# A change to a kernel

A Trainium2 kernel in raw Bass. Each change is traced through the code before it is run; then its result is given, and at the end why.

## The inputs

From the reference program:

~~~python
D_MODEL = 1024
BATCH = 1
SEQ = 256
DEPTH = 1
GRID_W = 64
CTX_LEN = 256
N_MOD = 6
EPS = 1e-6
MLA_HEADS = 4
MLA_Q_RANK = 256
MLA_KV_RANK = 128
MLA_NOPE = 128
MLA_ROPE = 64
MLA_V = 128
MLA_QK = MLA_NOPE + MLA_ROPE
ROPE_AXIS = MLA_ROPE // 2
ROPE_BASE = 10000.0
Q_BLOCK = 128
ML_HEADS = 4
ML_QK = 64
ML_V = 128
ML_CHUNK = 64
CONV_W = 3
FGATE_BIAS_LO = 3.0
FGATE_BIAS_HI = 6.0
MLA_COLS = MLA_Q_RANK + MLA_KV_RANK + MLA_ROPE
ML_COLS = 2 * ML_HEADS * ML_QK + 2 * ML_HEADS * ML_V + 4 * ML_HEADS
IN_COLS = MLA_COLS + ML_COLS
MIX_WIDTH = MLA_HEADS * MLA_V + ML_HEADS * ML_V
PEER_HEADS = 8
N_KEYS = 128
N_EXPERTS = N_KEYS * N_KEYS
PEER_DK = 256
PEER_DKH = PEER_DK // 2
PEER_TOPK = 16
PEER_BLOCK = 128
DEPTH_2 = 2
HEAD_DIM = 64
N_ATTN_HEADS = 8
ATTN_WIDTH = N_ATTN_HEADS * HEAD_DIM
DILATED_PATTERNS = ((128, 1), (512, 4), (2048, 16))
ROPE_THETA = 10000.0
NEG_INF = -1e30
N_DELTA_HEADS = 4
DELTA_DK = 128
DELTA_DV = 128
DELTA_K_WIDTH = N_DELTA_HEADS * DELTA_DK
def setup_inputs(seed=0):
    out = dict(first_inputs(seed))
    for name, value in second_inputs(seed + 1).items():
        if name != "x":
            out[name + "_2"] = value
    return out
def setup_inputs(seed=0):
    import zlib
    import numpy as np
    out = dict(_drawn_inputs(seed))
    spreads = {}
    factors = {'g_norm1': 8.0,
     'g_cq': 8.0,
     'g_ckv': 8.0,
     'g_qn': 8.0,
     'g_kn': 8.0,
     'b_igate': 64.0,
     'g_mlstm': 51.064,
     'g_norm2': 22.992,
     'ffn_conv_b_2': 26.751,
     'dn_norm_w_2': 8.0,
     'norm_pre_mix_2': 4.618,
     'norm_post_mix_2': 7.254,
     'norm_pre_ffn_2': 5.313,
     'norm_post_ffn_2': 7.549}
    for name, (base, spread) in spreads.items():
        noise = np.random.default_rng([zlib.crc32(name.encode()), seed]).standard_normal(out[name].shape)
        drawn = base * np.exp(spread * noise) if base else spread * noise
        out[name] = __import__('jax').numpy.asarray(drawn.astype(out[name].dtype))
    for name, factor in factors.items():
        out[name] = (out[name] * factor).astype(out[name].dtype)
    return out
~~~

## The kernel

This version passes the check below. Parts that the changes do not touch are left out, as marked.

~~~python
from contextlib import ExitStack
import numpy as np
import concourse.bass as bass
from concourse import mybir
F32 = mybir.dt.float32
U32 = mybir.dt.uint32
ALU = mybir.AluOpType
ACT = mybir.ActivationFunctionType
AX = mybir.AxisListType
P = 128
D = 1024
KT = D // P
SEQ, CTX = 256, 256
ALL = SEQ + CTX
EPS = 1e-6
NEG = -1e30
QR, KVR, ROPE, NOPE, VD, HEADS = 256, 128, 64, 128, 128, 4
QK = NOPE + ROPE
MLQK = 64
MLA_COLS = QR + KVR + ROPE
PH, NKEYS, TOPK = 8, 128, 16
PICKS = PH * TOPK
DEPTH = 2
AH, AD = 8, 64
# ... lines 25 to 27 left out
BATCHES = [(0, 0), (0, 1), (1, 0), (1, 1)]
PARTS = [(0, 0, 0, 1), (0, 0, 1, 2)] + [(u // 4, u % 4, 0, 2) for u in range(1, 8)]
FIRST = [128 * i + 32 * b + 16 * lo for i, b, lo, hi in PARTS]
WSLOTS = 4
WCOLS = 520
SLOT = KT * WCOLS
IDENT = 0
# ... lines 35 to 43 left out
BASE = NCONST
def constants():
# ... lines 46 to 62 left out
    count = np.zeros((SEQ, SEQ))
# ... lines 64 to 70 left out
    row, col = (t // 64).astype(f), (t % 64).astype(f)
# ... lines 72 to 78 left out
    for at, table in ((ROPE1, cos), (ROPE1 + 2 * ROPE, sin), (ROPE2, cos2), (ROPE2 + 2 * AD, sin2)):
# ... lines 80 to 90 left out
def program(nc, a, out):
    with ExitStack() as ctx:
        sems = {}
        def sem(name):
            if name not in sems:
                sems[name] = ctx.enter_context(nc.semaphore(name))
            return sems[name]
        X = ctx.enter_context(nc.sbuf_tensor("residual", [P, 2, D], F32))
        XT = ctx.enter_context(nc.sbuf_tensor("activations_T", [P, KT * ALL], F32))
# ... lines 100 to 104 left out
        PS = ctx.enter_context(nc.psum_tensor("psum", [P, 8, 512], F32))
        def v(at, *dims, of=AR, parts=P):
            n = int(np.prod(dims))
            assert at + n <= of.shape[-1], (at, dims)
            ap = of[0:parts, at:at + n]
            names = "abcd"[:len(dims)]
            if len(dims) == 1:
                return ap
            return ap.rearrange(f"p ({' '.join(names)}) -> p {' '.join(names)}", **dict(zip(names[1:], dims[1:])))
# ... lines 114 to 119 left out
        ident = v(IDENT, P)
# ... lines 121 to 126 left out
        MODB = v(BASE + 4096, 4, D)
# ... lines 128 to 130 left out
        R6 = R5 + 4416
        R7 = R6 + 3072
        R8 = R7 + 2048
# ... lines 134 to 140 stand in the diff
        MACC = v(R7, 2, 512)
        MACL = v(BASE + 3072, 2, 512)
        XTv = XT[:, :].rearrange("p (k t) -> p k t", k=KT)
# ... lines 144 to 148 left out
        VML = v(R9, 4, 512)
# ... lines 150 to 167 left out
        MMASK = v(R6, 4, ALL)
        TMP = [v(R5 + n * ALL, ALL) for n in range(3)] + [v(0, ALL, of=XT)]
        COMB = v(R5 + 2880, 2, ALL)
# ... lines 171 to 178 stand in the diff
        SCR = v(LEVEL, 4, NKEYS)
        CANDR = v(LEVEL, 2, 256)
# ... lines 181 to 186 left out
        SEL = v(LEVEL + 1248, 2, 2, TOPK)
        SUM2 = v(LEVEL + 1312, 2)
# ... lines 189 to 204 stand in the diff
            return PQT[:, b % 2, :, :] if (i, b) != (0, 0) else PQT00
        NW = v(BASE, 2, D)
        HN2 = v(R9, 2, D)
# ... lines 208 to 260 left out
        SS, MS, RS, HALF, MX, SM, RC, MN = (small(32) for _ in range(8))
# ... lines 262 to 265 left out
        LF, LT1, LT2, FCOL, BCOL, IG = (small(4, 8) for _ in range(6))
        FLO, DEN = small(4), small(4)
# ... lines 268 to 277 left out
        PICKW = v(3104, 2, PICKS, of=XT)
# ... lines 279 to 282 left out
        UNIT = PICKS // 4
        AHEAD = 214
        QAT = (60, 76, 92, 104)
# ... lines 286 to 328 left out
        PAIRS = AH // 2
        ATT_STEPS = PAIRS + 2
# ... lines 331 to 350 left out
        landed, count = [], [0] * WSLOTS
# ... lines 352 to 355 left out
        at = {}
# ... lines 357 to 359 left out
        d_full, d_free, a_full, a_free = sem("d_full"), sem("d_free"), sem("a_full"), sem("a_free")
        block = ctx.enter_context(nc.Block())
        @block.tensor
        def _(pe):
            mm, turn = nc.tensor.matmul, nc.tensor.transpose
            c = {"d": 0, "a": 0, "w": 0}
            def bank_d():
                c["d"] += 1
                if c["d"] > 4:
                    pe.wait_ge(d_free, c["d"] - 4)
                return PS[:, (c["d"] - 1) % 4, :]
            def bank_a():
                c["a"] += 1
                if c["a"] > 4:
                    pe.wait_ge(a_free, c["a"] - 4)
                return PS[:, 4 + (c["a"] - 1) % 4, :]
# ... lines 376 to 384 left out
            def modulation(lo, hi):
                for b in range(lo, hi):
                    w = weights(512)
                    o = bank_d()
                    for k in range(KT):
                        ins = mm(o, SILC[:, k, 0:1].to_broadcast([P, P]), w[:, k, :], start=k == 0, stop=k == KT - 1)
                    ins.then_inc(d_full, 1)
                    was_read("d")
# ... lines 393 to 538 left out
            def mla():
# ... lines 540 to 575 left out
            def gated(i, o):
                pe.wait_ge(sem("hml_gated"), i + 1)
                for h in range(HEADS):
                    ins = turn(o[:, h * P:(h + 1) * P], HML[:, i, h * VD:(h + 1) * VD], ident)
                ins.then_inc(a_full, 1)
            def output(bank, i, b, lo, hi):
                for k in range(lo, hi):
                    ins = mm(bank, MIXT[:, k, i * P:(i + 1) * P], wout[k // 4][:, k % 4, b * 512:(b + 1) * 512], start=k == 0, stop=k == KT - 1)
                return ins
            def h2_turned(i):
                pe.wait_ge(sem("h2_ready"), i + 1)
                for h in range(2):
                    o = bank_a()
                    for q in range(4):
                        ins = turn(o[:, q * P:(q + 1) * P], H2[i][:, (4 * h + q) * P:(4 * h + q + 1) * P], ident)
                    ins.then_inc(a_full, 1)
                at["h2t"] = c["a"]
            def queries(i, b):
# ... lines 594 to 609 left out
            def first_queries(hh):
# ... lines 611 to 619 left out
            def first_scores(hh):
                pe.wait_ge(sem("keys_first"), 16)
                pe.wait_ge(a_free, at["first_pqt", hh])
                o = bank_a()
                for q in range(2):
                    ins = mm(o[:, q * P:(q + 1) * P], PQT00[:, 2 * hh + q, :], KEYS00[:, 2 * hh + q, :], start=True, stop=True)
                ins.then_inc(a_full, 1)
                at["first_sc", hh] = c["a"]
            def scores(i, b):
                pe.wait_ge(sem("keys_in"), 16)
                pe.wait_ge(a_free, at["pqt"][i, b])
                keys = KEYS[:, 4 * b:4 * b + 4, :] if b else KEYS00
                o = bank_a()
                for q in range(4):
                    ins = mm(o[:, q * P:(q + 1) * P], queries_of(i, b)[:, q, :], keys[:, q, :], start=True, stop=True)
                ins.then_inc(a_full, 1)
                at["sc"][i, b] = c["a"]
            pe.wait_ge(sem("bcol_ready"), 1)
            pe.wait_ge(sem("mconv"), 4)
            def spread(hp):
                for hh in range(2):
                    for d in range(2):
                        h = d * 4 + 2 * hp + hh
                        o = bank_d()
# ... lines 644 to 664 stand in the diff
                    o = bank_a()
                    at["gated"] = c["a"]
                    gated(0, o)
                    outputs.append(bank_d())
                    output(outputs[1], 0, 1, 0, 4)
                    pe.wait_ge(a_free, at["gated"])
# ... lines 671 to 711 stand in the diff
            pe.wait_ge(a_free, at["gated"])
# ... lines 713 to 721 stand in the diff
            for b in range(4):
                coming[QAT[b] + 8] = lambda b=b: scores(1, b)
            def transposed(m, i, count):
                pe.wait_ge(sem("hn2_ready"), count)
                for h in range(2):
                    o = bank_a()
# ... lines 728 to 746 left out
            for i in range(2):
                o0, o1 = bank_d(), bank_d()
                for m in range(PICKS):
# ... lines 750 to 752 left out
                    if n == PICKS - 12:
                        at["h2_back"] = c["a"]
                    if n in added:
                        continue
                    j = summed[n]
# ... lines 758 to 765 stand in the diff
                m = following if L else first
                at["L"].append(m)
                def products(bank, half, k0, f0, tiles, moving):
                    for g in range(2):
                        e = slice((2 * half + g) * P, (2 * half + g + 1) * P)
# ... lines 771 to 805 left out
                step, turned = iter(range(ATT_STEPS)), []
# ... lines 807 to 1064 left out
                def gated(i):
                    pe.wait_ge(sem("do_gated"), 2 * L + i + 1)
                    o = bank_a()
                    for h in range(DH):
                        ins = turn(o[:, h * P:(h + 1) * P], TQ[:, 0, i, h * P:(h + 1) * P], ident)
                    ins.then_inc(a_full, 1)
                    return c["a"]
# ... lines 1072 to 1187 left out
        def _(sp):
# ... lines 1189 to 1234 left out
            for i in range(2):
                sp.wait_ge(sem("x_ready"), 4 * DEPTH + 3 + i)
                sp.dma_start(out[0, i * P:(i + 1) * P, :], X[:, i, :]).then_inc(sem("stored"), 16)
            sp.wait_ge(sem("stored"), 2 * 16)
        @block.gpsimd
        def _(pool):
            nc.gpsimd.memset(HALF[:, :], -0.5).then_inc(sem("half"), 1)
            pool.wait_ge(sem("half"), 1)
            norm = iter(range(1, 100))
            def rsqrt(n, lo=0):
                pool.wait_ge(sem("ms_ready"), next(norm))
                nc.gpsimd.tensor_tensor(RS[:, lo:n], MS[:, lo:n], HALF[:, lo:n], ALU.pow).then_inc(sem("rs_ready"), 1)
# ... lines 1247 to 1251 left out
            pool.dma_start(GOUT[:, :], a["g_mlstm"].to_broadcast([P, 512])).then_inc(sem("gout_in"), 16)
# ... lines 1253 to 1256 left out
            pool.dma_start(MMASK[:, :, :], a["mmask"].rearrange("p (a t) -> p a t", a=4)).then_inc(sem("mmask_in"), 16)
            pool.wait_ge(sem("ml_max"), 2)
            pool.dma_start(G2[:, :], a["g_norm2"].to_broadcast([P, D])).then_inc(sem("g2_in"), 16)
            pool.wait_ge(a_full, at["mla_s"][3])
# ... lines 1261 to 1278 stand in the diff
                if g == AHEAD - 30:
                    gains(0, "norm_pre_mix_2", 0)
                if g == AHEAD - 4:
                    rsqrt(1, 0)
# ... lines 1283 to 1294 stand in the diff
                    rsqrt(2, 1)
                pool.wait_ge(sem("hn2_ready"), 4 * L + 2)
# ... lines 1297 to 1317 left out
                pool.wait_ge(sem("x_ready"), 4 * L + 6)
# ... lines 1319 to 1335 left out
                    pool.wait_ge(sem("x_ready"), 4 * L + 8)
                    gains(1, "norm_post_mix_2", L + 1)
        @block.scalar
        def _(act):
            af = nc.scalar.activation
            c = {"a": 0}
            def full():
                c["a"] += 1
                act.wait_ge(a_full, c["a"])
                return PS[:, 4 + (c["a"] - 1) % 4, :]
# ... lines 1346 to 1350 left out
                ins.then_inc(sem("ss_ready"), 1)
# ... lines 1352 to 1356 left out
            ins.then_inc(sem("ss_ready"), 1)
# ... lines 1358 to 1377 left out
            ins.then_inc(sem("ss_ready"), 1)
# ... lines 1379 to 1425 left out
            af(LT1[:, :, :], LT1[:, :, :], ACT.Exp, scale=-1.0).then_inc(sem("lf_exp"), 1)
# ... lines 1427 to 1429 left out
            def mla():
                u = next(mla_step)
                if 1 <= u <= 8:
                    o = full()
                    act.copy(PT[:, (u - 1) % 2, :, :], o.rearrange("p (s q) -> p s q", s=4)).then_inc(a_free, 1)
                if u < 8:
                    o = full()
                    act.wait_ge(sem("mla_max"), u + 1)
                    af(EXPS[:, u % 2, :], o, ACT.Exp, bias=MX[:, u:u + 1], scale=float(QK) ** -0.5, accum_out=SM[:, u:u + 1]).then_inc(a_free, 1)
            mla()
            mla()
            def head_squares(i, hp, o):
                for hh in range(2):
# ... lines 1443 to 1445 left out
                    ins = af(HJUNK, o[:, hh * VD:(hh + 1) * VD], ACT.Square, accum_out=SS[:, 4 * i + h:4 * i + h + 1])
                ins.then_inc(a_free, 1)
                if hp:
                    act.drain().then_inc(sem("ss_ready"), 1)
            def gated(i):
# ... lines 1451 to 1456 stand in the diff
            def queries(i, b):
                o = full()
                act.copy(queries_of(i, b), o.rearrange("p (f t) -> p f t", f=4)).then_inc(a_free, 1)
            def scores(i, b):
                o = full()
                act.copy(SC[:, b, :, :], o.rearrange("p (c k) -> p c k", c=4)).then_inc(a_free, 1)
            def first_queries(hh):
                o = full()
                act.copy(PQT00[:, 2 * hh:2 * hh + 2, :], o[:, 0:2 * P].rearrange("p (f t) -> p f t", f=2)).then_inc(a_free, 1)
            def first_scores(hh):
                o = full()
                act.copy(SC[:, 0, 2 * hh:2 * hh + 2, :], o[:, 0:2 * P].rearrange("p (c k) -> p c k", c=2)).then_inc(a_free, 1)
            def pick_exp(k):
                i, b, lo, hi = PARTS[k]
                act.wait_ge(sem("best_ready"), k + 1)
                gw = GW[:, i, b * UNIT + lo * TOPK:b * UNIT + hi * TOPK]
                af(gw, gw, ACT.Exp).then_inc(sem("best_exp"), 1)
            def heads_mixed(i, hp):
# ... lines 1475 to 1489 stand in the diff
                        act.wait_ge(sem("x_ready" if h else "x_half"), 1)
                        e = slice(h * 512, h * 512 + 512)
# ... lines 1492 to 1512 stand in the diff
                    o = full()
                    act.copy(XTP[:, 4 * h:4 * h + 4, i * P:(i + 1) * P], o.rearrange("p (k t) -> p k t", k=4)).then_inc(a_free, 1)
            for n in range(2 * PICKS):
                i, m = n // PICKS, n % PICKS
# ... lines 1517 to 1523 stand in the diff
                    queries(1, QAT.index(n - ND))
                if n - ND - 8 in QAT:
                    b = QAT.index(n - ND - 8)
                    act.wait_ge(sem("eidx"), b + 2)
                    scores(1, b)
# ... lines 1529 to 1534 left out
                if n == AHEAD - 16:
                    act.wait_ge(sem("x_ready"), 3)
# ... lines 1537 to 1547 left out
                if j >= ND:
                    act.wait_ge(sem("v_used"), j - ND + 1)
                act.drain()
                act.mul(DIAG[:, j % ND, :], ident, PICKW[:, i, m:m + 1]).then_inc(sem("diag"), 1)
            for L in range(DEPTH):
                m = at["L"][L]
                def x_squares(i, count):
                    act.wait_ge(sem("x_ready"), count)
# ... lines 1556 to 1568 left out
                step = iter(range(ATT_STEPS))
# ... lines 1570 to 1686 left out
                    ins.then_inc(sem("ss_ready"), 1)
# ... lines 1688 to 1738 left out
                out_squares(0, 1, 2).then_inc(sem("ss_ready"), 1)
# ... lines 1740 to 1746 left out
                out_squares(1, 0, 4).then_inc(sem("ss_ready"), 1)
# ... lines 1748 to 1751 left out
        def _(dve):
            tt, ts, stt, ttr = nc.vector.tensor_tensor, nc.vector.tensor_scalar, nc.vector.scalar_tensor_tensor, nc.vector.tensor_tensor_reduce
            copy = nc.vector.tensor_copy
            c = {"d": 0, "norm": 0}
            def full():
                c["d"] += 1
                dve.wait_ge(d_full, c["d"])
                return PS[:, (c["d"] - 1) % 4, :]
            def mean_of(parts):
                c["norm"] += 1
                dve.wait_ge(sem("ss_ready"), c["norm"])
                for lo, hi, width in parts:
                    ins = ts(MS[:, lo:hi], SS[:, lo:hi], 1.0 / width, EPS, ALU.mult, ALU.add)
                ins.then_inc(sem("ms_ready"), 1)
# ... lines 1766 to 1770 left out
            def modulation(lo, hi):
                for b in range(lo, hi):
                    dst = MODB[:, b // 2 - 2, b % 2 * 512:b % 2 * 512 + 512]
                    o = full()
                    tt(dst, o, dst, ALU.add).then_inc(d_free, 1)
# ... lines 1776 to 1791 left out
            def all_of(steps):
                for _ in steps:
                    pass
# ... lines 1795 to 1905 left out
            def mla_probabilities():
                u = next(mla_early, None)
                if u is not None:
                    dve.wait_ge(a_free, at["mla_s"][u - 1])
                    nc.vector.reciprocal(RC[:, u - 1:u], SM[:, u - 1:u])
                    dve.drain()
                    ts(EXPS[:, (u - 1) % 2, :], EXPS[:, (u - 1) % 2, :], RC[:, u - 1:u], None, ALU.mult).then_inc(sem("mla_p"), 1)
            def mla():
# ... lines 1914 to 1926 left out
            ts(LT1[:, :, :], LT1[:, :, :], 1.0, None, ALU.add).then_inc(sem("lf_plus1"), 1)
# ... lines 1928 to 1930 left out
            tt(LF[:, :, :], LT2[:, :, :], LT1[:, :, :], ALU.subtract).then_inc(sem("lf_ready"), 1)
# ... lines 1932 to 1934 left out
            for d in range(2):
                o = full()
                copy(FCOL[:, :, 4 * d:4 * d + 4], o[:, 0:16].rearrange("p (j n) -> p j n", j=4)).then_inc(d_free, 1)
            dve.drain()
            tt(BCOL[:, :, :], IG[:, :, :], FCOL[:, :, :], ALU.subtract).then_inc(sem("bcol_ready"), 1)
            mla()
            def gate(i):
                dve.wait_ge(sem("rs_ready"), c["norm"])
                for h in range(HEADS):
                    e = slice(h * VD, (h + 1) * VD)
                    stt(HML[:, i, e], HML[:, i, e], RS[:, 4 * i + h:4 * i + h + 1], GOUT[:, e], ALU.mult, ALU.mult)
                dve.drain()
                tt(HML[:, i, :], HML[:, i, :], OML[:, i, :], ALU.mult).then_inc(sem("hml_gated"), 1)
            def h2_begin(i):
                tt(H2[i], X[:, i, :], MODB[:, 2, :], ALU.mult)
            def h2_end(i):
# ... lines 1951 to 2022 stand in the diff
                dve.drain()
                yield
# ... lines 2025 to 2038 left out
            def search(k):
# ... lines 2040 to 2085 left out
            def pre_norm(i, loads):
# ... lines 2087 to 2090 left out
                ts(HN2[:, i, :], HN2[:, i, :], RS[:, i:i + 1], None, ALU.mult).then_inc(sem("hn2_ready"), 1)
            def post_norm(i, weighted_by_gain):
                c["norm"] += 1
                dve.wait_ge(sem("ss_ready"), c["norm"])
                ts(MS[:, i:i + 1], SS[:, 16 + 2 * i:17 + 2 * i], 1.0 / D, EPS, ALU.mult, ALU.add)
                dve.drain()
                stt(MS[:, i:i + 1], SS[:, 17 + 2 * i:18 + 2 * i], 1.0 / D, MS[:, i:i + 1], ALU.mult, ALU.add).then_inc(sem("ms_ready"), 1)
                weighted_by_gain()
                dve.wait_ge(sem("rs_ready"), c["norm"])
                dve.drain()
                stt(X[:, i, :], MON[:, i, :], RS[:, i:i + 1], X[:, i, :], ALU.mult, ALU.add).then_inc(sem("x_ready"), 1)
                dve.drain()
            def gathered(i):
                dve.drain()
                for h in range(2):
                    e = slice(h * 512, (h + 1) * 512)
                    o = full()
                    tt(PROD[:, e], o, MODB[:, 3, e], ALU.mult).then_inc(d_free, 1)
                    dve.drain()
                    ins = tt(X[:, i, e], X[:, i, e], PROD[:, e], ALU.add)
                ins.then_inc(sem("x_ready"), 1)
# ... lines 2112 to 2118 stand in the diff
                if n in opened:
                    ts(ACC, row, w, None, ALU.mult).then_inc(sem("v_added"), 1)
                else:
                    stt(ACC, row, w, ACC, ALU.mult, ALU.add).then_inc(sem("v_added"), 1)
            def add_sum(i, half):
                e = slice(half * 512, half * 512 + 512)
                dve.drain()
# ... lines 2126 to 2135 stand in the diff
                if i == 0:
                    n = c["d"]
                    c["d"] += 4
                    dve.wait_ge(sem("h2_back"), 2)
# ... lines 2140 to 2146 left out
            for n in range(2 * PICKS):
                i, m = n // PICKS, n % PICKS
                u, r = n // UNIT, n % UNIT
                if n == 0:
                    coming = search(1)
                if n == 11:
                    coming = search(2)
                if u and r == 0:
                    coming = search(u + 2) if u < 7 else iter(())
# ... lines 2156 to 2165 stand in the diff
                    mean_of([(1, 2, D)])
                if n == 20:
                    h2_end(1)
                if n == PICKS + 26:
                    gathered(0)
                if n == AHEAD - 12:
                    dve.wait_ge(sem("nw_in0"), 16)
                    tt(HN2[:, 0, :], X[:, 0, :], NW[:, 0, :], ALU.mult)
                    mean_of([(0, 1, D)])
                if n == AHEAD - 4:
                    dve.wait_ge(sem("rs_ready"), c["norm"])
# ... lines 2177 to 2183 stand in the diff
                for half in range(2):
                    if n - half in CLOSED:
                        add_sum(CLOSED.index(n - half), half)
# ... lines 2187 to 2200 left out
            for L in range(DEPTH):
# ... lines 2202 to 2206 left out
                def quarter_sums(w, t1, t2, t4, done):
                    b11, b12, b21, b22 = (w[:, k:k + 4, f:f + 256] for k in (0, 4) for f in (0, 256))
                    tt(t1, b12, b11, ALU.subtract).then_inc(done, 1)
                    dve.drain()
                    yield
                    tt(b12, b22, b12, ALU.subtract).then_inc(done, 1)
                    tt(t2, b22, t1, ALU.subtract).then_inc(done, 1)
# ... lines 2214 to 2270 left out
                step, early = iter(range(ATT_STEPS)), iter(range(PAIRS))
# ... lines 2272 to 2283 left out
                def attend():
                    h = next(step)
                    if h < PAIRS:
                        n = 4 * h
                        for e in range(2):
                            o = full()
                            for i in range(2):
                                seg, m = slice(i * P, (1 + 2 * i) * P), n + 2 * e + i
                                ins = ttr(out=ETMP[:, h % 2, e, i:1 + 2 * i, :].rearrange("p s q -> p (s q)"), in0=o[:, seg], in1=v(DILM + i * P, (i + 1) * P),
                                          scale=float(AD) ** -0.5, scalar=-3e38, op0=ALU.add, op1=ALU.max, accum_out=MN[:, m:m + 1])
# ... lines 2294 to 2377 left out
                dve.wait_ge(sem("ss_ready"), c["norm"])
                ts(MS[:, 0:16], SS[:, 0:16], EPS, None, ALU.add).then_inc(sem("ms_ready"), 1)
# ... lines 2380 to 2634 left out
~~~

## The check

Each version is built for the chip and then run in the instruction-level simulator with its race detector on. The run must end, and the outputs must be finite and agree with the reference within bounds. A version can fail by a data race, a semaphore race, a deadlock, NaN or inf, wrong values, a read of memory that it has not written, or a refusal by the build. The simulator fills memory that was never written with NaN and refuses most reads of bytes that still belong to an earlier tile.

## Change 1, to the kernel above

~~~diff
--- before.py
+++ after.py
@@ -134,7 +134,7 @@
         R9 = R8 + 1536
         XC = v(R3, 2, D)
         G2 = v(R6, D)
-        KEYS = v(R9, 16, NKEYS)
+        KEYS = v(R8 - 512, 16, NKEYS)
         HN = v(BASE, 4, D)
         MROW = v(R7, 2 * D, parts=3)
         BROW = v(R9, 2 * D, parts=2)
@@ -171,8 +171,8 @@
         HML = v(R6 + 2048, 2, 512)
         MLPT = v(512, 2, 4, P, of=XT)
         MTMP = v(R6, 2, 512)
-        MIX1 = v(BASE, 2, 512)
-        H2 = [v(R6, D), v(BASE, D)]
+        MIX1 = [v(3584, 512, of=XT), v(R9 + 1536, 512)]
+        H2 = [v(R6, D), v(0, D, of=XT)]
         H2T = [v(BASE + 3072, KT, P), v(0, KT, P, of=XT)]
         XSQ = [v(BASE + 3072, D), v(BASE + 4096, D)]
         GW = v(ROPE1, 2, PICKS)
@@ -189,16 +189,19 @@
         assert LEVEL + 1314 <= NCONST
         YSQ0 = v(BASE + 3072, D)
         PROD = v(BASE + 6144, D)
-        DOTJ = [v(1024, D, of=XT), v(BASE + 4096, D)]
         SC = v(BASE + 8192, 4, 4, NKEYS)
         NU, NV = 5, 8
-        UROWS = [v(BASE + n, D) for n in (1024, 2048, 12288, 14336, 15360)]
-        VROWS = [v(BASE + n, D) for n in (20480, 17408, 13312, 16384, 18432, 19456, 10240, 11264)]
-        PQT = v(BASE + 21504, 2, 4, P)
+        UROWS = [v(BASE + n, D) for n in (1024, 2048, 12288, 15168, 4096)]
+        VROWS = [v(BASE + n, D) for n in (16704, 17728, 19776, 20800, 13312, 10240, 18752, 11264)]
+        PQT = v(R9, 2, 4, P)
         PQT00 = v(3072, 4, P, of=XT)
         KEYS00 = v(2048, 4, P, of=XT)
         ND = 4
-        DIAG = v(BASE + 22528, ND, P)
+        DIAG = v(R9 + 1024, ND, P)
+        def u_row(n):
+            return v(BASE, D) if n % NU == 4 and n < 19 else UROWS[n % NU]
+        def v_row(n):
+            return v(BASE + 9216, D) if n == 5 else v(1024, D, of=XT) if n == 7 else VROWS[n % NV]
         EIDX = IDX[:, 0, :].rearrange("p (i m) -> p i m", i=2)
         XTP = v(0, KT, SEQ, of=XT)
         def queries_of(i, b):
@@ -644,21 +647,41 @@
                         for j in range(4):
                             ins = turn(o[:, j * P:(j + 1) * P], BCOL[:, j, h:h + 1].to_broadcast([P, P]), ident)
                         ins.then_inc(d_full, 1)
-            spread(0)
-            for n, (i, hp) in enumerate(BATCHES):
-                mla()
+            def score_products(i, hp):
                 for hh in range(2):
                     p0 = hh * MLQK
                     o = bank_d()
                     mm(o, QF[p0:p0 + MLQK, hp, i * P:(i + 1) * P], KF[p0:p0 + MLQK, hp, :], start=True, stop=True).then_inc(d_full, 1)
+            def weights_turned(n):
+                for hh in range(2):
+                    pe.wait_ge(sem("ml_p"), 2 * n + hh + 1)
+                    o = bank_a()
+                    for s in range(4):
+                        ins = turn(o[:, s * P:(s + 1) * P], COMB[:, hh, s * P:(s + 1) * P], ident)
+                    ins.then_inc(a_full, 1)
+                at["comb", n] = c["a"]
+            def value_products(n, hp):
+                pe.wait_ge(a_free, at["comb", n])
+                o = bank_a()
+                for hh in range(2):
+                    h = 2 * hp + hh
+                    for s in range(4):
+                        ins = mm(o[:, hh * VD:(hh + 1) * VD], MLPT[:, hh, s, :], VML[:, s, h * VD:(h + 1) * VD], start=s == 0, stop=s == 3)
+                ins.then_inc(a_full, 1)
+            def h2_back(i, bank, ready):
+                for h in range(2):
+                    o = bank()
+                    for q in range(4):
+                        ins = turn(o[:, q * P:(q + 1) * P], H2T[i][:, 4 * h + q, :], ident)
+                    ins.then_inc(ready, 1)
+            spread(0)
+            for n, (i, hp) in enumerate(BATCHES[:3]):
+                mla()
+                score_products(i, hp)
                 if n < 2:
                     modulation_sum(10 + n)
-                if n == 3:
-                    h2_turned(0)
-                    first_queries(0)
-                if n != 2:
                     mla()
-                if n == 2:
+                else:
                     wout += [weights()[:, 0:4 * D].rearrange("p (k n) -> p k n", k=4) for half in range(2)]
                     outputs = [bank_d()]
                     output(outputs[0], 0, 0, 0, 4)
@@ -671,41 +694,33 @@
                     for b in range(2):
                         output(outputs[b], 0, b, 4, KT).then_inc(d_full, 1)
                     mla()
-                if n == 3:
-                    first_scores(0)
-                    outputs = [bank_d() for b in range(2)]
-                    pe.wait_ge(d_free, c["d"] - 2)
-                    output(outputs[0], 1, 0, 0, 4)
-                for hh in range(2):
-                    pe.wait_ge(sem("ml_p"), 2 * n + hh + 1)
-                    o = bank_a()
-                    for s in range(4):
-                        ins = turn(o[:, s * P:(s + 1) * P], COMB[:, hh, s * P:(s + 1) * P], ident)
-                    ins.then_inc(a_full, 1)
-                if n < 3:
-                    spread(BATCHES[n + 1][1])
-                else:
-                    output(outputs[1], 1, 1, 0, 2)
-                pe.wait_ge(a_free, c["a"])
-                o = bank_a()
-                for hh in range(2):
-                    h = 2 * hp + hh
-                    for s in range(4):
-                        ins = mm(o[:, hh * VD:(hh + 1) * VD], MLPT[:, hh, s, :], VML[:, s, h * VD:(h + 1) * VD], start=s == 0, stop=s == 3)
-                ins.then_inc(a_full, 1)
-            at["ml_v_read"] = c["a"]
-            output(outputs[1], 1, 1, 2, 4).then_inc(sem("wout_low"), 1)
+                weights_turned(n)
+                spread(BATCHES[n + 1][1])
+                if n < 2:
+                    value_products(n, hp)
+            h2_turned(0)
+            mla()
+            first_queries(0)
+            mla()
+            heads_taken = c["d"]
+            first_scores(0)
+            value_products(2, BATCHES[2][1])
+            score_products(*BATCHES[3])
+            at["ml_qk_read"] = c["d"]
+            outputs = [bank_d() for b in range(2)]
+            at["out1"] = c["d"]
+            pe.wait_ge(d_free, heads_taken)
+            output(outputs[0], 1, 0, 0, 4)
+            output(outputs[1], 1, 1, 0, 4).then_inc(sem("wout_low"), 1)
             last_read[ON_PE[at["wout"]]] = ("o", 1)
-            at["out1"] = c["d"]
-            def h2_back(i, bank, ready):
-                for h in range(2):
-                    o = bank()
-                    for q in range(4):
-                        ins = turn(o[:, q * P:(q + 1) * P], H2T[i][:, 4 * h + q, :], ident)
-                    ins.then_inc(ready, 1)
-            h2_back(0, bank_d, sem("h2_back"))
             first_queries(1)
             first_scores(1)
+            h2_back(0, bank_d, sem("h2_back"))
+            weights_turned(3)
+            value_products(3, BATCHES[3][1])
+            at["ml_v_read"] = c["a"]
+            for _ in queries(0, 1):
+                pass
             o = bank_a()
             at["gated"] = c["a"]
             gated(1, o)
@@ -713,9 +728,10 @@
             output(outputs[0], 1, 0, 4, KT).then_inc(d_full, 1)
             output(outputs[1], 1, 1, 4, KT).then_inc(d_full, 3)
             last_read[ON_PE[at["wout"] + 1]] = ("d", at["out1"])
-            coming = {6: lambda: scores(0, 1), 27: lambda: scores(0, 2), 34: lambda: h2_turned(1), 50: lambda: scores(0, 3),
+            scores(0, 1)
+            coming = {27: lambda: scores(0, 2), 34: lambda: h2_turned(1), 50: lambda: scores(0, 3),
                       PICKS - 12: lambda: h2_back(1, bank_a, a_full)}
-            for i, b, last, count in [(0, 1, 1, 1), (0, 2, 20, 8), (0, 3, 42, 8)] + [(1, b, QAT[b], 8 if b < 3 else 4) for b in range(4)]:
+            for i, b, last, count in [(0, 2, 20, 8), (0, 3, 42, 8)] + [(1, b, QAT[b], 8 if b < 3 else 4) for b in range(4)]:
                 pieces = queries(i, b)
                 for n in range(last - count + 1, last + 1):
                     coming[n] = lambda pieces=pieces, count=count: [next(pieces) for _ in range(8 // count)]
@@ -758,8 +774,8 @@
                     last = n == max(k for k in summed if k // PICKS == i)
                     pe.wait_ge(sem("diag"), j + 1)
                     pe.wait_ge(sem(f"v_row{n % NV}"), 16 * (n // NV + 1))
-                    mm(o0, DIAG[:, j % ND, :], VROWS[n % NV][:, 0:512], start=m == 0, stop=last)
-                    mm(o1, DIAG[:, j % ND, :], VROWS[n % NV][:, 512:1024], start=m == 0, stop=last).then_inc(sem("v_used"), 1)
+                    mm(o0, DIAG[:, j % ND, :], v_row(n)[:, 0:512], start=m == 0, stop=last)
+                    mm(o1, DIAG[:, j % ND, :], v_row(n)[:, 512:1024], start=m == 0, stop=last).then_inc(sem("v_used"), 1)
                 pe.drain().then_inc(d_full, 3 if i else 2)
             at["L"], at["ffn_w"], at["mix_w"] = [], [], []
             for L in range(DEPTH):
@@ -1261,18 +1277,21 @@
             pool.dma_start(KEYS00[:, :, :], a["sub_keys_T"][:, 0:4 * NKEYS].rearrange("p (c k) -> p c k", c=4)).then_inc(sem("keys_first"), 16)
             rsqrt(4)
             rsqrt(1)
-            pool.wait_ge(a_full, at["ml_v_read"])
+            pool.wait_ge(d_full, at["ml_qk_read"])
             pool.dma_start(KEYS[:, 4:16, :], a["sub_keys_T"][:, 4 * NKEYS:].rearrange("p (c k) -> p c k", c=12)).then_inc(sem("keys_in"), 16)
-            rsqrt(8, 4)
             def gains(slot, name, layer):
                 pool.dma_start(NW[:, slot, :], a[name][layer:layer + 1, :].to_broadcast([P, D])).then_inc(sem(f"nw_in{slot}"), 16)
             for g in range(2 * PICKS):
                 i, m = g // PICKS, g % PICKS
                 if g in FIRST:
                     pool.wait_ge(sem("eidx"), FIRST.index(g) + 1)
+                if g == 2:
+                    pool.wait_ge(sem("ml_p"), 2 * len(BATCHES))
                 if g == 3:
-                    pool.wait_ge(a_full, at["gated"])
-                if g == 6:
+                    pool.wait_ge(a_full, at["comb", 3])
+                if g == 5:
+                    rsqrt(8, 4)
+                if g == 13:
                     pool.wait_ge(d_full, at["out1"])
                 if g == 22:
                     rsqrt(2, 1)
@@ -1283,12 +1302,14 @@
                 where = EIDX[:, i, m:m + 1]
                 if g >= NU:
                     pool.wait_ge(sem("u_used"), g - NU + 1)
-                nc.gpsimd.indirect_dma_start(UROWS[g % NU], None, a["expert_u"], bass.IndirectOffsetOnAxis(ap=where, axis=0)).then_inc(sem(f"u_row{g % NU}"), 16)
+                nc.gpsimd.indirect_dma_start(u_row(g), None, a["expert_u"], bass.IndirectOffsetOnAxis(ap=where, axis=0)).then_inc(sem(f"u_row{g % NU}"), 16)
+                if g == 6:
+                    pool.wait_ge(a_full, at["gated"])
                 if g - NV in added:
                     pool.wait_ge(sem("v_added"), added[g - NV] + 1)
                 elif g >= NV:
                     pool.wait_ge(sem("v_used"), summed[g - NV] + 1)
-                nc.gpsimd.indirect_dma_start(VROWS[g % NV], None, a["expert_v"], bass.IndirectOffsetOnAxis(ap=where, axis=0)).then_inc(sem(f"v_row{g % NV}"), 16)
+                nc.gpsimd.indirect_dma_start(v_row(g), None, a["expert_v"], bass.IndirectOffsetOnAxis(ap=where, axis=0)).then_inc(sem(f"v_row{g % NV}"), 16)
             for L in range(DEPTH):
                 m = at["L"][L]
                 if L == 0:
@@ -1451,6 +1472,7 @@
                 o = full()
                 act.copy(MIXT[:, 4:8, i * P:(i + 1) * P], o.rearrange("p (k t) -> p k t", k=4)).then_inc(a_free, 1)
             def h2_turned(i):
+                act.wait_ge(a_full, c["a"] + 2)
                 for h in range(2):
                     o = full()
                     act.copy(H2T[i][:, 4 * h:4 * h + 4, :], o.rearrange("p (k t) -> p k t", k=4)).then_inc(a_free, 1)
@@ -1475,15 +1497,18 @@
                 o = full()
                 act.copy(HML[:, i, 2 * hp * VD:(2 * hp + 2) * VD], o[:, 0:2 * VD])
                 head_squares(i, hp, o)
-            for n, (i, hp) in enumerate(BATCHES):
+            def exponentials(n):
                 act.wait_ge(sem("ml_max"), n + 1)
                 for q in range(4):
                     af(TMP[q], TMP[q], ACT.Exp, bias=MX[:, 8 + q:9 + q])
                 af(FLO[:, :], FLO[:, :], ACT.Exp).then_inc(sem("ml_exp"), 1)
+            def weights_turned():
+                for hh in range(2):
+                    o = full()
+                    act.copy(MLPT[:, hh, :, :], o.rearrange("p (s q) -> p s q", s=4)).then_inc(a_free, 1)
+            for n, (i, hp) in enumerate(BATCHES[:3]):
+                exponentials(n)
                 mla()
-                if n == 3:
-                    h2_turned(0)
-                    first_queries(0)
                 if n == 2:
                     gated(0)
                     for h in range(2):
@@ -1492,21 +1517,27 @@
                         ins = af(XSQ[0][:, e], X[:, 0, e], ACT.Square, accum_out=SS[:, 16 + h:17 + h])
                     ins.then_inc(sem("ss_ready"), 1)
                 mla()
-                if n == 3:
-                    first_scores(0)
-                for hh in range(2):
-                    o = full()
-                    act.copy(MLPT[:, hh, :, :], o.rearrange("p (s q) -> p s q", s=4)).then_inc(a_free, 1)
-                heads_mixed(i, hp)
+                weights_turned()
+                if n < 2:
+                    heads_mixed(i, hp)
+            h2_turned(0)
+            mla()
+            exponentials(3)
+            mla()
+            first_queries(0)
+            first_scores(0)
+            heads_mixed(*BATCHES[2])
             first_queries(1)
             first_scores(1)
-            gated(1)
             pick_exp(0)
-            for b in range(2):
-                n = at["out1"] - 1 + b
-                act.wait_ge(d_full, n)
-                act.copy(MIX1[:, b, :], PS[:, (n - 1) % 4, :]).then_inc(d_free, 1)
-            coming = {2: lambda: queries(0, 1), 7: lambda: scores(0, 1), 24: lambda: queries(0, 2), 31: lambda: scores(0, 2),
+            weights_turned()
+            heads_mixed(*BATCHES[3])
+            def output_taken():
+                for b in range(2):
+                    n = at["out1"] - 1 + b
+                    act.wait_ge(d_full, n)
+                    act.copy(MIX1[b], PS[:, (n - 1) % 4, :]).then_inc(d_free, 1)
+            coming = {5: output_taken, 6: lambda: scores(0, 1), 24: lambda: queries(0, 2), 31: lambda: scores(0, 2),
                       38: lambda: h2_turned(1), 46: lambda: queries(0, 3), 54: lambda: scores(0, 3), 12: lambda: pick_exp(1), 29: lambda: pick_exp(2)}
             def turned(i):
                 for h in range(2):
@@ -1517,7 +1548,10 @@
                 u, r = n // UNIT, n % UNIT
                 if n in coming:
                     coming[n]()
-                if n == 4:
+                if n == 3:
+                    queries(0, 1)
+                    gated(1)
+                if n == 9:
                     act.wait_ge(sem("x_ready"), 2)
                     squares([(XSQ[1], X[:, 1, :], 1)])
                 if n - ND in QAT:
@@ -1951,72 +1985,6 @@
                 dve.wait_ge(sem("rs_ready"), c["norm"])
                 dve.drain()
                 stt(H2[i], H2[i], RS[:, i:i + 1], MODB[:, 1, :], ALU.mult, ALU.add).then_inc(sem("h2_ready"), 1)
-            dve.wait_ge(sem("mmask_in"), 16)
-            dve.wait_ge(sem("gout_in"), 16)
-            for n, (i, hp) in enumerate(BATCHES):
-                mla_probabilities()
-                for hh in range(2):
-                    for d in range(2):
-                        q = 2 * hh + d
-                        o = full()
-                        ttr(out=TMP[q], in0=o, in1=MMASK[:, 2 * i + d, :], scale=1.0, scalar=-3e38, op0=ALU.add, op1=ALU.max,
-                            accum_out=MN[:, 8 + q:9 + q]).then_inc(d_free, 1)
-                dve.drain()
-                ts(MX[:, 8:12], MN[:, 8:12], -1.0, None, ALU.mult)
-                stt(FLO[:, :].rearrange("p (h d) -> p h d", h=2), MN[:, 8:12].rearrange("p (h d) -> p h d", h=2), -1.0,
-                    FCOL[:, 2 + i, :].rearrange("p (d h) -> p h d", d=2)[:, 2 * hp:2 * hp + 2, :], ALU.mult, ALU.subtract)
-                dve.drain()
-                ts(FLO[:, :], FLO[:, :], 88.0, None, ALU.min).then_inc(sem("ml_max"), 1)
-                if n == 2:
-                    mean_of([(0, 4, VD)])
-                if n == 3:
-                    h2_end(0)
-                mla()
-                if n == 2:
-                    gate(0)
-                mla_probabilities()
-                dve.wait_ge(sem("ml_exp"), n + 1)
-                for hh in range(2):
-                    o = full()
-                    for d in range(2):
-                        q = 2 * hh + d
-                        ins = ttr(out=TMP[q], in0=TMP[q], in1=o, scale=float(MLQK) ** -0.5, scalar=0.0, op0=ALU.mult, op1=ALU.add, accum_out=DEN[:, q:q + 1])
-                    ins.then_inc(d_free, 1)
-                dve.drain()
-                stt(FLO[:, :], DEN[:, :], -1.0, FLO[:, :], ALU.mult, ALU.max)
-                dve.drain()
-                tt(DEN[:, :], DEN[:, :], FLO[:, :], ALU.max)
-                dve.drain()
-                nc.vector.reciprocal(RC[:, 8:12], DEN[:, :])
-                dve.drain()
-                if n == 3:
-                    mla()
-                for hh in range(2):
-                    ts(COMB[:, hh, :], TMP[2 * hh], RC[:, 8 + 2 * hh:9 + 2 * hh], None, ALU.mult)
-                dve.drain()
-                for hh in range(2):
-                    stt(COMB[:, hh, :], TMP[2 * hh + 1], RC[:, 9 + 2 * hh:10 + 2 * hh], COMB[:, hh, :], ALU.mult, ALU.add).then_inc(sem("ml_p"), 1)
-                if n < 2:
-                    modulation(10 + n, 11 + n)
-                if n == 2:
-                    dve.wait_ge(sem("g2_in"), 16)
-                    stt(MODB[:, 2, :], MODB[:, 2, :], 1.0, G2[:, :], ALU.add, ALU.mult)
-                    dve.drain()
-                    for b in range(2):
-                        e = slice(b * 512, (b + 1) * 512)
-                        o = full()
-                        tt(MTMP[:, b, :], o, MODB[:, 0, e], ALU.mult).then_inc(d_free, 1)
-                        dve.drain()
-                        tt(X[:, 0, e], X[:, 0, e], MTMP[:, b, :], ALU.add).then_inc(sem("x_ready" if b else "x_half"), 1)
-                    dve.drain()
-                    h2_begin(0)
-                    c["norm"] += 1
-                    dve.wait_ge(sem("ss_ready"), c["norm"])
-                    ts(MS[:, 0:1], SS[:, 16:17], 1.0 / D, EPS, ALU.mult, ALU.add)
-                    dve.drain()
-                    stt(MS[:, 0:1], SS[:, 17:18], 1.0 / D, MS[:, 0:1], ALU.mult, ALU.add).then_inc(sem("ms_ready"), 1)
-                if n < 3:
-                    mla()
             def top16(values, best, index, rest, n):
                 for k in range(n):
                     nc.vector.max(best[:, k, 0:8], values[:, k, :])
@@ -2112,7 +2080,7 @@
                 dve.drain()
             def add_row(n):
                 i, m, j = n // PICKS, n % PICKS, added[n]
-                row, w = VROWS[n % NV], PICKW[:, i, m:m + 1]
+                row, w = v_row(n), PICKW[:, i, m:m + 1]
                 dve.wait_ge(sem("weighted"), j + 1)
                 dve.wait_ge(sem(f"v_row{n % NV}"), 16 * (n // NV + 1))
                 dve.drain()
@@ -2126,10 +2094,73 @@
                 tt(PROD[:, e], ACC[:, e], MODB[:, 3, e], ALU.mult)
                 dve.drain()
                 tt(X[:, i, e], X[:, i, e], PROD[:, e], ALU.add)
-            for step in enumerate(search(0)):
-                if step[0] == 13:
-                    mean_of([(4, 8, VD)])
-            gate(1)
+            dve.wait_ge(sem("mmask_in"), 16)
+            dve.wait_ge(sem("gout_in"), 16)
+            for n, (i, hp) in enumerate(BATCHES):
+                if n == 3:
+                    h2_end(0)
+                mla_probabilities()
+                for hh in range(2):
+                    for d in range(2):
+                        q = 2 * hh + d
+                        o = full()
+                        ttr(out=TMP[q], in0=o, in1=MMASK[:, 2 * i + d, :], scale=1.0, scalar=-3e38, op0=ALU.add, op1=ALU.max,
+                            accum_out=MN[:, 8 + q:9 + q]).then_inc(d_free, 1)
+                dve.drain()
+                ts(MX[:, 8:12], MN[:, 8:12], -1.0, None, ALU.mult)
+                stt(FLO[:, :].rearrange("p (h d) -> p h d", h=2), MN[:, 8:12].rearrange("p (h d) -> p h d", h=2), -1.0,
+                    FCOL[:, 2 + i, :].rearrange("p (d h) -> p h d", d=2)[:, 2 * hp:2 * hp + 2, :], ALU.mult, ALU.subtract)
+                dve.drain()
+                ts(FLO[:, :], FLO[:, :], 88.0, None, ALU.min).then_inc(sem("ml_max"), 1)
+                if n == 2:
+                    mean_of([(0, 4, VD)])
+                mla()
+                if n == 2:
+                    gate(0)
+                if n == 3:
+                    mla()
+                    all_of(search(0))
+                mla_probabilities()
+                dve.wait_ge(sem("ml_exp"), n + 1)
+                for hh in range(2):
+                    o = full()
+                    for d in range(2):
+                        q = 2 * hh + d
+                        ins = ttr(out=TMP[q], in0=TMP[q], in1=o, scale=float(MLQK) ** -0.5, scalar=0.0, op0=ALU.mult, op1=ALU.add, accum_out=DEN[:, q:q + 1])
+                    ins.then_inc(d_free, 1)
+                dve.drain()
+                stt(FLO[:, :], DEN[:, :], -1.0, FLO[:, :], ALU.mult, ALU.max)
+                dve.drain()
+                tt(DEN[:, :], DEN[:, :], FLO[:, :], ALU.max)
+                dve.drain()
+                nc.vector.reciprocal(RC[:, 8:12], DEN[:, :])
+                dve.drain()
+                for hh in range(2):
+                    ts(COMB[:, hh, :], TMP[2 * hh], RC[:, 8 + 2 * hh:9 + 2 * hh], None, ALU.mult)
+                dve.drain()
+                for hh in range(2):
+                    stt(COMB[:, hh, :], TMP[2 * hh + 1], RC[:, 9 + 2 * hh:10 + 2 * hh], COMB[:, hh, :], ALU.mult, ALU.add).then_inc(sem("ml_p"), 1)
+                if n < 2:
+                    modulation(10 + n, 11 + n)
+                if n == 2:
+                    dve.wait_ge(sem("g2_in"), 16)
+                    stt(MODB[:, 2, :], MODB[:, 2, :], 1.0, G2[:, :], ALU.add, ALU.mult)
+                    dve.drain()
+                    for b in range(2):
+                        e = slice(b * 512, (b + 1) * 512)
+                        o = full()
+                        tt(MTMP[:, b, :], o, MODB[:, 0, e], ALU.mult).then_inc(d_free, 1)
+                        dve.drain()
+                        tt(X[:, 0, e], X[:, 0, e], MTMP[:, b, :], ALU.add).then_inc(sem("x_ready" if b else "x_half"), 1)
+                    dve.drain()
+                    h2_begin(0)
+                    c["norm"] += 1
+                    dve.wait_ge(sem("ss_ready"), c["norm"])
+                    ts(MS[:, 0:1], SS[:, 16:17], 1.0 / D, EPS, ALU.mult, ALU.add)
+                    dve.drain()
+                    stt(MS[:, 0:1], SS[:, 17:18], 1.0 / D, MS[:, 0:1], ALU.mult, ALU.add).then_inc(sem("ms_ready"), 1)
+                if n < 3:
+                    mla()
             pick_softmax(0)
             dve.drain()
             def h2_bank(i):
@@ -2156,10 +2187,18 @@
                 if m == 0:
                     h2 = h2_bank(i)
                 if n == 3:
+                    mean_of([(4, 8, VD)])
+                if n == 5:
+                    gate(1)
+                if n == 8:
                     dve.wait_ge(d_free, at["out1"])
-                    tt(MIX1, MIX1, MODB[:, 0, :].rearrange("p (b e) -> p b e", b=2), ALU.mult)
-                    dve.drain()
-                    tt(X[:, 1, :], X[:, 1, :], MIX1.rearrange("p b e -> p (b e)"), ALU.add).then_inc(sem("x_ready"), 1)
+                    for b in range(2):
+                        tt(MIX1[b], MIX1[b], MODB[:, 0, b * 512:(b + 1) * 512], ALU.mult)
+                    dve.drain()
+                    for b in range(2):
+                        e = slice(b * 512, (b + 1) * 512)
+                        ins = tt(X[:, 1, e], X[:, 1, e], MIX1[b], ALU.add)
+                    ins.then_inc(sem("x_ready"), 1)
                     dve.drain()
                     h2_begin(1)
                 if n == 14:
@@ -2177,7 +2216,7 @@
                     ts(HN2[:, 0, :], HN2[:, 0, :], RS[:, 0:1], None, ALU.mult).then_inc(sem("hn2_ready"), 1)
                 dve.wait_ge(sem(f"u_row{n % NU}"), 16 * (n // NU + 1))
                 dve.drain()
-                ttr(out=DOTJ[n >= UNIT], in0=UROWS[n % NU], in1=h2, scale=1.0, scalar=0.0, op0=ALU.mult, op1=ALU.add,
+                ttr(out=u_row(n), in0=u_row(n), in1=h2, scale=1.0, scalar=0.0, op0=ALU.mult, op1=ALU.add,
                     accum_out=DOT[:, i, m:m + 1]).then_inc(sem("u_used"), 1)
                 if n - LAG in added:
                     add_row(n - LAG)
~~~

### Trace

1. The diff in order.
 - Layout: KEYS to R8-512; MIX1 split over XT 3584 and R9+1536; H2[1] to XT 0.
 - DOTJ dropped; UROWS and VROWS moved; PQT and DIAG placed on R9; `u_row` and `v_row` added.
 - PE: batch 3 unrolled around h2, the first queries and the first scores; `value_products(2)` delayed; `queries(0, 1)` and `scores(0, 1)` early.
 - Pool: keys wait on `d_full`; new waits at g = 2, 3, 6, 13; `rsqrt(8, 4)` at g = 5.
 - ACT: extra wait in `h2_turned`; batch 3 reordered; `output_taken` at n = 5.
 - DVE: batch loop moved after the search code, `search(0)` inside batch 3, `gate(1)` at n = 5, X[1] update at n = 8, dot product in place.

2. Count of `mla()`. PE in this section: before 2+2+2+2 = 8; after 2+2+2 and two loose calls = 8. ACT: 2 initial + 6 + 2 = 10, u = 0..9. DVE: still 8. All agree.

3. Does the A-bank order match? PE: turned(2) twice, h2 twice, mla, first_queries(0), mla, first_scores(0), value(2), first_queries(1), first_scores(1), turned(3) twice, value(3), queries(0,1), gated(1), scores(0,1). ACT places its last `mla()` before `first_queries(0)`, PE after. ACT at u = 9 takes no bank, since both branches (`1 <= u <= 8`, `u < 8`) are false. In the version before, both engines had that call after first_queries, so PE takes no A bank there either, or the count would have shifted. ACT n = 3 then does queries(0,1) and gated(1), and n = 6 scores(0,1). The order matches.

4. D banks. PE: spread(3) four, mla, mla (call the count H), scores H+1 and H+2, outputs H+3 and H+4, h2_back H+5 and H+6. DVE in batch 3: four spread banks, two mla, two scores; `h2_bank` then skips four. `d_full` reaches H+2, then +1 and +3 gives H+6. ACT waits for H+3 and H+4. This agrees.

5. Can `d_free` be met by mixed increments? H2_back waits for H+1 and H+2, freed only by DVE. ACT's two frees follow `d_full` H+3, which PE raises after h2_back. DVE waits for H+4 at n = 8. The increments are ordered.

6. Deadlock around `search(0)`. DVE waits for first_scores(0) on ACT. ACT before that needs h2 (`h2_end(0)`, done first in DVE batch 3), `ml_max` 4 (raised before the search) and mla. PE reaches first_scores(0) without batch 3 scores. PE's `d_free` H is met by the two DVE mla calls. ACT `pick_exp(0)` waits for search(0), whose inputs are already copied. PE h2_back needs DVE to take the scores, which needs `ml_exp` 4, given earlier by ACT. No cycle.

7. The second DVE `mla()` now precedes the second `mla_probabilities()` of batch 3. Would that call make probabilities the step needs? The calls use `next(mla_early, None)`. One early call stands before each of steps 2..9, and step 9 needs no new probabilities, as heads are 0..7 and ACT copies the last PT at u = 8. Among these calls that fits seven items and a None on the eighth. The iterator's definition is left out, so a small doubt stays.

8. Loop entry. Pool g = 0..4 needs no `u_used`. At g = 2 it waits for `ml_p` 8, which DVE raises before its loop. DVE n = 3 needs rows 0..3, then raises `ms_ready`; Pool g = 5 computes the root; DVE n = 5 gates after using row 4. Pool g = 5 needs `ms_ready` from n = 3 only. PE gated(1) follows n = 5; ACT waits for it at its n = 3. Visible DVE steps n = 3 and 4 need nothing from ACT's loop. `output_taken` at ACT n = 5 then feeds DVE n = 8. Closed.

9. Norm order. Batch 2 heads, X[0], heads of i = 1 (n = 3), X[1] (n = 14). ACT: head squares before its loop, XSQ[1] at n = 9. Pool: `rsqrt(4)`, `rsqrt(1)`, `rsqrt(8, 4)`, `rsqrt(2, 1)` at g = 22. Same order everywhere.

10. Addresses. Rows at 15168, 16704, 18752, 19776 have COMB, R6, HML, R7 distances, so R5 = BASE+12288 fits, giving R8 = 21824, R9 = 23360.
 - Row V0 (16704) covers H2[0], turned before the scores that fed `search(0)`.
 - V1 (17728) covers MMASK 2 and 3, read by DVE before search(0).
 - U2 (12288) and V4 (13312) cover TMP; `ml_p` 8 closes both.
 - U3 (15168) is COMB; `at["comb", 3]` closes it. V6 is HML; the gated wait stands just before its gather.
 - VROWS end at 21824, where KEYS[4:] begins. KEYS[4:] ends at R9.

11. XT. H2[1] and H2T[1] share 0..1024. ACT overwrites H2, half by half behind its `full()` waits, and `act.wait_ge(a_full, c["a"] + 2)` first waits for both banks. V7 at 1024..2048 overlaps MLPT to 1536; Pool's gated wait at g = 6 follows value(3) in PE's in-order matmuls. H2[1] at n = 8 follows ACT's `output_taken`, later still. MIX1[0] ends at 4096, the XT width.

12. R9. PQT, DIAG and MIX1[1] lie on VML. ACT writes them after heads_mixed(3), whose `full()` waits for the last VML read. HN2[0] on PQT comes at n = 202, after scores(1,3) near 112. HN2[1] would cover DIAG, but X[1] is final only after all sums, so PE is done with DIAG.

13. MODB[0] against U slot 4 at BASE+4096. Before n = 19 the slot is BASE (n = 4, 9, 14). Gather 19 waits for `u_used` 15, after n = 14, past the MODB[0] read (n = 8) and the XSQ[1] norm (n = 14).

14. V5 at 9216 covers SC[2:4], written by ACT from n = 31 on. Row 13 reuses the V slot at 10240 only after the row 5 use, so row 5 is done long before. At g = 5 the gated wait has not come, so if OML lay at 9216 `gate(1)` would race with it. The address of OML is left out; nothing printed puts it there.

15. In-place `ttr` writes the U row it reads at equal indices, and `u_used` comes after. KEYS waits for `at["ml_qk_read"]`, after the last QF/KF product in PE order. MIXT is guarded by `out1` at g = 13.

16. Weighing: no fault follows from the printed lines. The riskiest new access is H2T[1] written over H2[1], closed by ACT's `a_full` waits. The hidden places of OML and the weight slots leave some doubt. The forecast is a pass.

Verdict before the run: it passes the check (chance of passing: 77 in 100).

### Result

The version deadlocked.

~~~text
DeadlockException: Deadlock detected!
simulate(): machine quiescent with 7 timeline(s) still parked — deadlock:
  Core 0: PE waits for ACT, ACT waits for PE.
  Core 0: PE is stuck at I-912 (EventSemaphore, just before kernel.py:777): d_free (Sem101) is 66 and must be >= 67. ACT I-8279 (TensorCopy, kernel.py:1539) would add 1, but comes 2 instructions after I-8276, where ACT is stuck; 222 more instructions would add to it.
  Core 0: ACT is stuck at I-8276 (Drain, just before kernel.py:1585): v_used (Sem150) is 0 and must be >= 1. PE I-915 (Matmult, kernel.py:778) would add 1, but comes 3 instructions after I-912, where PE is stuck; 190 more instructions would add to it.
  Core 0: PL is stuck at I-5846 (RegisterMove, just before kernel.py:1312): v_used (Sem150) is 0 and must be >= 1. PE I-915 (Matmult, kernel.py:778) would add 1, but comes 3 instructions after I-912, where PE is stuck; 190 more instructions would add to it.
  Core 0: DVE is stuck at I-11463 (TensorTensor, kernel.py:2196): d_free (Sem101) is 66 and must be >= 68. ACT I-8279 (TensorCopy, kernel.py:1539) would add 1, but comes 2 instructions after I-8276, where ACT is stuck; 222 more instructions would add to it.
  Core 0: SP is stuck at I-5644 (EventSemaphore, just before kernel.py:1210): u_used (Sem200) is 8 and must be >= 190. DVE I-15334 (ISA, kernel.py:2219) would add 1, but comes 9 instructions after I-11463, where DVE is stuck; 247 more instructions would add to it.
~~~

## Trying a fix

The first expert-sum bank has number `at["out1"] + 3` (`h2_back` takes two between), so `bank_d()` waits for `d_free` 67, one below the 68 (`at["out1"]`) that DVE awaits at `n == 8`. Only `output_taken` gives 67 and 68. Change 1 put it at ACT `n = 5`, behind the `DIAG` write of `n = 4`. With `ND = 4`, `j = 4` needs `v_used` 1. PE raises that only after its first product pair, which needs the bank. Thus PE and ACT wait for each other; Pool and DVE follow. Trace step 8 calls this entry closed without counting that pair. The copies must follow `gated(1)` at `n = 3`, which PE needs for the output, and precede diagonal 4. The head of `n = 4` is the one later step that does both.

~~~diff
--- before.py
+++ after.py
@@ -1538,5 +1538,5 @@
                     act.wait_ge(d_full, n)
                     act.copy(MIX1[b], PS[:, (n - 1) % 4, :]).then_inc(d_free, 1)
-            coming = {5: output_taken, 6: lambda: scores(0, 1), 24: lambda: queries(0, 2), 31: lambda: scores(0, 2),
+            coming = {4: output_taken, 6: lambda: scores(0, 1), 24: lambda: queries(0, 2), 31: lambda: scores(0, 2),
                       38: lambda: h2_turned(1), 46: lambda: queries(0, 3), 54: lambda: scores(0, 3), 12: lambda: pick_exp(1), 29: lambda: pick_exp(2)}
             def turned(i):
~~~

At `n = 4` the copies run before the wait on `v_used`. PE has already raised `d_full`, since it stands past both output products, so `d_free` reaches 68 and PE and DVE go on. The A banks keep their order, and `scores(0, 1)` stays at `n = 6`. No address or count changes. The risk is what the deadlock hid: a race over left-out tiles such as `OML`, or a late slot reuse in the moved rows. A pass is somewhat likelier than not. Chance of passing: 68 in 100.

The patched version passed the check.

The run confirms that freeing both output banks at the head of ACT's `n = 4` ends the deadlock, and that no race or wrong value lay behind it in the simulator; the patched version was not run on a chip. The patch cures the fault and adds no wait. It keeps the rest of the change and gives up one iteration of the delay of `output_taken`. A call right after `gated(1)` at `n = 3` would meet the same need.

## Why change 1 failed

The rule comes from the code: with a ring of `ND` slots, everything that PE needs from ACT before its first product pair has to stand ahead of ACT's write of diagonal `ND`. Before the change the two copies stood before the loop, so the same slot wait was harmless. A chip would hang too: the Trainium skill's page on debugging hangs names unsatisfiable semaphore waits as a cause.

The trace in hindsight. The trace missed the fault. Step 4 stopped the D count at H+6 and never took the next two banks, `o0, o1 = bank_d(), bank_d()`, whose waits are H+3 and H+4. Step 5 had named ACT as the source of those two frees but checked only for mixed increments. Step 8 assumed that ACT reaches `n = 5`; no step ran ACT's `DIAG` ring for j = 0 to 4. Step 6's "No cycle" covered only the part before the loop.

The printed code showed the order, although the filling of `summed` is left out; the message shows that ACT stands at the wait for `v_used` 1 before the copies. `ND = 4` lets ACT write four `DIAG` blocks before it needs a `v_used`, and `coming[n]()` stands before the `DIAG` write. ACT taking at n = 31 the scores that PE makes at 27 shows the same distance of four. The address steps do not bear on this failure, and step 16's "no fault follows from the printed lines" is false. Step 8 also has a harmless slip: `mean_of` at DVE `n = 3` stands before the wait for row 3, so it needs rows 0 to 2 only.

The doubts of steps 7, 14 and 16 over left-out lines were no part of it: the patched version passed with every address as the change set it, and with `scores(0, 1)` still at ACT's `n = 6`.

To carry over. When a bank-freeing copy moves into a loop that writes a ring of ND slots, carry the bank count on to the consumer's next `bank_d()` calls. Check that the copy comes before the slot wait that needs that consumer's first release; the head of the same iteration is early enough.
